# A change to a kernel

A Trainium2 kernel in raw Bass. Each change is traced through the code before it is run; then its result is given, and at the end why.

## The inputs

From the reference program:

~~~python
D_MODEL = 1024
BATCH = 1
SEQ = 1024
DEPTH = 2
N_EVEN = (DEPTH + 1) // 2
N_ODD = DEPTH // 2
HEAD_DIM = 64
ATTN_HEADS = D_MODEL // (2 * HEAD_DIM)
ATTN_KV_HEADS = max(1, ATTN_HEADS // 4)
WINDOW = 128
ATTN_BLOCK = 128
SSM_D_INNER = D_MODEL // 2
SSM_HEAD_DIM = 64
SSM_HEADS = SSM_D_INNER // SSM_HEAD_DIM
SSM_GROUPS = 2
SSM_D_STATE = 128
SSM_CONV = 4
SSM_CHUNK = 128
SSM_CONV_CH = SSM_D_INNER + 2 * SSM_GROUPS * SSM_D_STATE
Q_COLS = ATTN_HEADS * HEAD_DIM
KV_COLS = ATTN_KV_HEADS * HEAD_DIM
MIX_WIDTH = Q_COLS + SSM_D_INNER
IN_COLS = Q_COLS + 2 * KV_COLS + SSM_D_INNER + SSM_CONV_CH + SSM_HEADS
CONV_CH = D_MODEL
CONV_KERNEL = 31
MOE_GROUPS = 4
MOE_EXPERTS_PER_GROUP = 8
MOE_EXPERTS = MOE_GROUPS * MOE_EXPERTS_PER_GROUP
MOE_TOP_K = 2
EXPERT_FF = D_MODEL // 2
MOE_BLOCK = 128
RMS_EPS = 1e-6
LN_EPS = 1e-5
kernel_name = 'hybrid_swa_ssd_conformer_hmoe'
~~~

The reference program's inputs, by name, type and shape:

~~~text
x: float32 [1, 1024, 1024]
mix_norm_g: float32 [1, 1024]
w_in: float32 [1, 1024, 2312]
q_norm_g: float32 [1, 64]
k_norm_g: float32 [1, 64]
attn_sinks: float32 [1, 8]
ssm_conv_w: float32 [1, 4, 1024]
ssm_conv_b: float32 [1, 1024]
ssm_dt_bias: float32 [1, 8]
ssm_a_log: float32 [1, 8]
ssm_d: float32 [1, 8]
ssm_out_norm_g: float32 [1, 512]
w_out: float32 [1, 1024, 1024]
conv_norm_g: float32 [1, 1024]
conv_w_pw1: float32 [1, 1024, 2048]
conv_b_pw1: float32 [1, 2048]
conv_w_dw: float32 [1, 31, 1024]
conv_b_dw: float32 [1, 1024]
conv_ln_g: float32 [1, 1024]
conv_ln_b: float32 [1, 1024]
conv_w_pw2: float32 [1, 1024, 1024]
conv_b_pw2: float32 [1, 1024]
moe_norm_g: float32 [2, 1024]
moe_w_group: float32 [2, 1024, 4]
moe_b_group: float32 [2, 4]
moe_w_expert: float32 [2, 1024, 32]
moe_b_expert: float32 [2, 4, 8]
moe_w_gate_up: float32 [2, 32, 1024, 1024]
moe_w_down: float32 [2, 32, 512, 1024]
~~~

## The kernel

This version passes the check below. Parts that the changes do not touch are left out, as marked.

~~~python
from contextlib import ExitStack
import math
import numpy as np
import concourse.bass as bass
import concourse.mybir as mybir
from concourse.alu_op_type import AluOpType as ALU
F32 = mybir.dt.float32
I32 = mybir.dt.int32
BF16 = mybir.dt.bfloat16
ACT = mybir.ActivationFunctionType
AX = mybir.AxisListType
P = 128
D = 1024
T = 1024
NT = T // P
KD = D // P
DH = 64
NH = 8
NKV = 2
NS = 8
DI = 512
# ... lines 22 to 38 left out
TB = 32
# ... lines 40 to 53 left out
class Link:
    def __init__(self, eng, sem, per=None):
        self.eng, self.sem, self.per, self.base, self.n = eng, sem, per, 0, 0
    def begin(self, turn):
        if self.per is not None and self.n:
            assert self.n == self.per, (self.n, self.per)
        self.base, self.n = turn * self.per, 0
    def __call__(self, ins):
        self.n += 1
        ins.then_inc(self.sem, 1)
        self.eng.wait_ge(self.sem, self.base + self.n)
G_IN, CONV_B, CONV_W, G_SSM, G_QK, ROWS = 0, 1, 2, 6, 7, 8
def at(i, n=1):
    return bass.ds(i, n)
def wait(eng, sem, value):
    if not (isinstance(value, int) and value <= 0):
# ... lines 70 to 87 left out
class Trunk:
    def __init__(self, nc, ins, out):
        self.nc, self.i, self.out = nc, ins, out
    def build(self):
        nc = self.nc
        with ExitStack() as ctx:
            self.ctx = ctx
            sb = lambda name, shape, dt=F32: ctx.enter_context(nc.sbuf_tensor(name, shape, dt))
            self.x = sb("x_res", [P, NT, D])
            self.ident = sb("ident", [P, P])
            self.upper = sb("upper", [P, P])
            self.ones = sb("ones", [P, P])
            self.mhalf = sb("mhalf", [P, 16])
            self.ps = ctx.enter_context(nc.psum_tensor("ps", [P, 8, 512], F32))
            self.rows_loaded = ctx.enter_context(nc.semaphore("rows_loaded"))
# ... lines 103 to 108 stand in the diff
            self.dma_sems = [{n: ctx.enter_context(nc.semaphore(f"{n}_{layer}")) for n in (
                "table_made", "gathered0", "gathered1", "gathered2", "stored0", "stored1", "stored2", "stored3", "stored4", "stored5",
                "over_gathered", "over_stored", "gu_loaded0", "wd_loaded0")} for layer in range(2)]
            self.w_router = [sb("w_router", [P, KD, NR])] * 2
            self.b_router = [sb("b_router", [P, NR])] * 2
            self.g_moe = [sb("g_moe", [P, KD])] * 2
            self.g_exp = [sb("g_exp", [P, KD])] * 2
            self.m_ss, self.m_rstd = sb("m_ss", [P, NT]), sb("m_rstd", [P, NT])
# ... lines 117 to 140 left out
def load_router(k, sp, n):
    I = k.i
    with k.nc.allow_non_contiguous_dma(reason="router weights and a gain by channel"):
        sp.dma_start(k.w_router[n][:, :, 0:NG], I["moe_w_group"][n].rearrange("(k p) n -> p k n", p=P)).then_inc(k.router_loaded, 16)
        sp.dma_start(k.w_router[n][:, :, NG:NR], I["moe_w_expert"][n].rearrange("(k p) n -> p k n", p=P)).then_inc(k.router_loaded, 16)
        sp.dma_start(k.g_moe[n][:], I["moe_norm_g"][n].rearrange("(k p) -> p k", p=P)).then_inc(k.router_loaded, 16)
        sp.dma_start(k.g_exp[n][:], I["moe_norm_g"][n].rearrange("(p k) -> p k", k=KD)).then_inc(k.router_loaded, 16)
        sp.dma_start(k.b_router[n][:, 0:NG], I["moe_b_group"][n].partition_broadcast(P)).then_inc(k.router_loaded, 16)
        sp.dma_start(k.b_router[n][:, NG:NR], I["moe_b_expert"][n].rearrange("g e -> (g e)").partition_broadcast(P)).then_inc(k.router_loaded, 16)
def mixer(k):
    nc, x, ident, upper, ones, mhalf, ps = k.nc, k.x, k.ident, k.upper, k.ones, k.mhalf, k.ps
    I = k.i
    with ExitStack() as ctx:
        sb = lambda name, shape, dt=F32: ctx.enter_context(nc.sbuf_tensor(name, shape, dt))
        sem = semaphores(nc, ctx)
# ... lines 156 to 161 left out
        dt_bias = sb("dt_bias", [P, NS])
        a_coef = sb("a_coef", [P, NS])
        d_skip = sb("d_skip", [P, NS])
# ... lines 165 to 168 left out
        xT = sb("m_xT", [P, KD, P])
# ... lines 170 to 175 left out
        kd = sb("kd", [P, NKV, 2, DH])
# ... lines 177 to 188 left out
        esink = sb("esink", [P, 2, 4])
        den = sb("den", [P, 2, 4])
        rden = sb("rden", [P, 2, 4])
        pT = s[:, :, :, :].rearrange("p g j k -> p g (j k)").rearrange("p g (s j q) -> p g s j q", s=2, j=4)
        t_dt = sb("t_dt", [P, 4, NS])
        dt = sb("dt", [P, 2, NS])
        a = sb("a", [P, NS])
        acum = sb("acum", [P, NS])
# ... lines 197 to 202 stand in the diff
        xde = sb("xde", [P, NS, DH])
        xskip = sb("xskip", [P, DI])
        btm = sb("btm", [P, 2 * P])
        state = sb("state", [P, NS, DH])
        y = sb("y", [P, NS, DH])
        y2 = y[:, :, :].rearrange("p h d -> p (h d)")
        sq_q, sq_k = y2, kd[:, 0, :, :].rearrange("p a d -> p (a d)")
        y_ss = sb("y_ss", [P, 1])
        y_r = sb("y_r", [P, 1])
        ycat = sb("ycat", [P, D])
        yT = sb("m_yT", [P, KD, P])
        attn_T = (yT[:, 0:4, :], ycat[:, 0:DI].rearrange("p (k t) -> p k t", k=4))
        x0_loaded, x1_loaded, x_loaded, small_loaded = sem("x0_loaded"), sem("x1_loaded"), sem("x_loaded"), sem("small_loaded")
        wq_loaded, wkv_loaded, wz_loaded, wx_loaded = [sem("wq0_loaded"), sem("wq1_loaded")], sem("wkv_loaded"), sem("wz_loaded"), [sem("wx0_loaded"), sem("wx1_loaded")]
        par_loaded, xT_loaded, xT_scaled = sem("m_par_loaded"), sem("m_xT_loaded"), sem("m_xT_scaled")
        rstd_turned, rstd_stored, rstd_spread = sem("rstd_turned"), sem("rstd_stored"), sem("rstd_spread")
        wo_loaded = sem("wo_loaded")
        consts, ident_ready, act_consts = sem("consts"), sem("ident_ready"), sem("act_consts")
# ... lines 221 to 227 stand in the diff
        pv_out, y_out, yT_ready, x_added = sem("pv_out"), sem("y_out"), sem("yT_ready"), sem("x_added")
        qk_squared, qk_summed, qk_rstd, qk_normed = sem("qk_squared"), sem("qk_summed"), sem("qk_rstd"), sem("qk_normed")
# ... lines 230 to 235 stand in the diff
        halo_ready, s_masked = sem("halo_ready"), sem("s_masked")
        v_ready, mask_ready = sem("v_ready"), sem("mask_ready")
        dve_link, act_link, pool_link = sem("dve_link"), sem("act_link"), sem("pool_link")
        waited = sem("waited")
        tile_squared, tile_rstd = sem("tile_squared"), sem("tile_rstd")
        PJ0, PJ1, TR, S4, S5, B6, B7 = 0, 1, 2, 4, 5, 6, 7
        out_banks = lambda c: {NT - 2: (PJ1, PJ0), NT - 1: (B6, B7)}.get(c, (PJ1, B7)) if isinstance(c, int) else (PJ1, B7)
        def turns(eng, turn):
# ... lines 244 to 252 left out
        def _(sp):
            tiles = I["x"].rearrange("b (c p) d -> p (b c) d", p=P)
            w = I["w_in"].rearrange("a (k p) n -> p (a k) n", p=P)
            w_q = w_in[:, :, Q0:K0].rearrange("p (h k) n -> p h k n", h=2)
            sp.dma_start(x[:, 0, :], tiles[:, 0, :]).then_inc(x0_loaded, 16)
            sp.dma_start(xT[:], I["x_turned"][0]).then_inc(xT_loaded, 16)
# ... lines 259 to 264 left out
            sp.wait_ge(hT_ready, 2)
            sp.dma_start(xT[:], I["x_turned"][1]).then_inc(xT_loaded, 16)
            for half in range(2):
                sp.dma_start(w_x[:, :, 512 * half:512 * half + 512], w[:, :, 1280 + 512 * half:1792 + 512 * half]).then_inc(wx_loaded[half], 16)
            sp.dma_start(x[:, 2:NT, :], tiles[:, 2:NT, :]).then_inc(x_loaded, 16)
            for g in range(NKV):
                sp.dma_start(w_out[DH * g:DH * g + DH, 0:4, :], I["w_out"][0, 4 * DH * g:4 * DH * g + 4 * DH, :].rearrange("(k p) n -> p k n", p=DH)).then_inc(wo_loaded, 16)
            sp.dma_start(w_out[:, 4:8, :], I["w_out"][0, DI:D, :].rearrange("(k p) n -> p k n", p=P)).then_inc(wo_loaded, 16)
            sp.wait_ge(hT_ready, 4)
            sp.dma_start(xT[:], I["x_turned"][2]).then_inc(xT_loaded, 16)
            sp.wait_ge(rstd_ready, 3)
            with nc.allow_non_contiguous_dma(reason="roots by tile"):
# ... lines 277 to 286 stand in the diff
            sp.wait_ge(x1_projected, NT)
            load_first_gate_up(k, sp, 0)
        @block.gpsimd
        def _(pool):
            link = Link(pool, pool_link)
            pool.memset(ident[:], 0.0).then_inc(consts, 1)
            pool.memset(upper[:], 1.0).then_inc(consts, 1)
            pool.memset(mhalf[:], -0.5).then_inc(consts, 1)
            pool.memset(mask[:], 0.0).then_inc(consts, 1)
            pool.wait_ge(consts, 4)
            pool.affine_select(out=ident[:], in_=ident[:], compare_op=ALU.not_equal, fill=1.0, base=0,
                               pattern=[[-1, P]], channel_multiplier=1).then_inc(ident_ready, 1)
            pool.affine_select(out=upper[:], in_=upper[:], compare_op=ALU.is_ge, fill=0.0, base=0,
# ... lines 300 to 310 left out
            aff = dict(fill=NEG, base=0, pattern=[[-1, P]], channel_multiplier=1)
# ... lines 312 to 314 left out
            seen = dict(fill=NEG, base=0, pattern=[[1, P]], channel_multiplier=-1)
# ... lines 316 to 336 left out
            def dt_and_rows(c, p):
                pool.tensor_tensor(dt[:, p, :], t_dt[:, 3, :], t_dt[:, 2, :], ALU.add).then_inc(dt_ready, 1)
                pool.wait_ge(dt_ready, c + 1)
                pool.tensor_tensor(a[:], dt[:, p, :], a_coef[:], ALU.mult).then_inc(a_ready, 1)
# ... lines 341 to 346 left out
            def turn(c, p, nxt, nxt2, it):
                link.base, link.n = c * TURN_LINKS_POOL + first, 0
                pool.wait_ge(dec_ready, c + 1)
                pool.wait_ge(cb_out, c + 1)
                pool.tensor_tensor(mt[:, 0:4, :], dec[:, 0:4, :], cbm[:, 0:1, :].to_broadcast([P, 4, P]), ALU.mult).then_inc(mt_ready, 1)
                pool.tensor_tensor(mt[:, 4:8, :], dec[:, 4:8, :], cbm[:, 1:2, :].to_broadcast([P, 4, P]), ALU.mult).then_inc(mt_ready, 1)
                pool.wait_ge(xb_out, 2 * c + 2)
                pool.tensor_tensor(xde[:], xdt[:], se[:, 1, :].unsqueeze(2).to_broadcast([P, NS, DH]), ALU.mult).then_inc(xde_ready, 1)
                if nxt2:
                    pool.wait_ge(xT_loaded, 16 * (c + 3))
                    take_wait()
# ... lines 358 to 364 stand in the diff
                    pool.tensor_copy(v[:, 1 - p, :], kvd[:, P:2 * P]).then_inc(v_ready, 1)
                if p == 0:
                    pool.wait_ge(s_out, 2 * c + 2)
                    take_wait()
                    pool.tensor_copy(mask[:, 0, P:2 * P], mask[:, 1, 0:P]).then_inc(mask_ready, 1)
                pool.wait_ge(y_squared, c + 1)
                take_wait()
                link(pool.tensor_scalar(y_r[:], y_ss[:], 1.0 / DI, RMS_EPS, ALU.mult, ALU.add))
# ... lines 373 to 381 left out
        def _(act):
            act.dma_start(par[:], I["mixer_rows"]).then_inc(par_loaded, 16)
# ... lines 384 to 390 left out
            for dst, name in ((sinks, "attn_sinks"), (dt_bias, "ssm_dt_bias"), (a_coef, "ssm_a_log"), (d_skip, "ssm_d")):
                act.dma_start(dst[:], I[name][0, :].partition_broadcast(P)).then_inc(small_loaded, 16)
            def q_evacuate(c):
                act.wait_ge(q_projected, c + 1)
                if not (isinstance(c, int) and c == 0):
                    act.wait_ge(qk_turned, c)
                act.activation(q_raw[:], ps[:, PJ0, :], ACT.Copy).then_inc(q_out, 1)
                act.wait_ge(q_out, c + 1)
                if not (isinstance(c, int) and c < 2):
                    act.wait_ge(ycat_ready, c - 1)
                act.activation(sq_q, q_raw[:], ACT.Square).then_inc(qk_squared, 1)
            def kv_evacuate(c):
                act.wait_ge(kv_projected, c + 1)
                if not (isinstance(c, int) and c == 0):
# ... lines 405 to 408 left out
                if not (isinstance(c, int) and c == 0):
                    act.wait_ge(qk_turned, c)
# ... lines 411 to 414 left out
            def x_evacuate(c, p, half):
                done, out = (x0_projected, x0_out) if half == 0 else (x1_projected, x1_out)
                bank = PJ1 if half == 0 else PJ0
                act.wait_ge(done, c + 1)
                if not (isinstance(c, int) and c == 0):
                    act.wait_ge(halo_ready, c)
                act.activation(cb[:, 4 * half:4 * half + 4, SCONV - 1:], ps[:, bank, :].rearrange("p (k t) -> p k t", k=4),
# ... lines 422 to 427 left out
            def silus(c, p):
                act.wait_ge(z_out, c + 1)
                if not (isinstance(c, int) and c == 0):
# ... lines 431 to 433 left out
                if not (isinstance(c, int) and c == 0):
                    act.wait_ge(y_done, c)
# ... lines 436 to 462 left out
            def probs_evacuate(c, g):
                act.wait_ge(probs_turned, 2 * c + g + 1)
# ... lines 465 to 467 left out
            def turn(c, p, nxt, nxt2, it):
                link.base, link.n = 2 * c + 2, 0
                if nxt:
                    q_evacuate(c + 1)
                act.wait_ge(xb_turned, c + 1)
# ... lines 473 to 477 left out
                act.activation(se[:], sm[:], ACT.Exp).then_inc(se_ready, 1)
                act.activation(dec[:], seg[:], ACT.Exp).then_inc(dec_ready, 1)
# ... lines 480 to 499 left out
        def _(dve):
            def scale_first(c):
                dve.wait_ge(xT_loaded, 16 * c + 16)
                link(dve.tensor_tensor(xT[:], xT[:], par[:, :, G_IN:G_IN + 1].to_broadcast([P, KD, P]), ALU.mult))
            def normalise(c, row):
                for half in range(2):
                    dve.tensor_tensor(hT[:, 4 * half:4 * half + 4, :], xT[:, 4 * half:4 * half + 4, :], row.to_broadcast([P, 4, P]), ALU.mult).then_inc(hT_ready, 1)
            def normalise_first(c):
                dve.wait_ge(rstd_turned, c + 1)
                normalise(c, ps[:, B6 + c, 0:P].unsqueeze(1))
            def qk_norm(c):
# ... lines 511 to 514 left out
                dve.tensor_tensor(qn[:].rearrange("p (h d) -> p h d", d=DH), q_raw[:].rearrange("p (h d) -> p h d", d=DH),
                                  qk_r[:, 0:8].unsqueeze(2).to_broadcast([P, NH, DH]), ALU.mult).then_inc(qk_normed, 1)
                for g in range(NKV):
                    ins = dve.tensor_scalar(kd[:, g, :, :], kvd[:, g * DH:(g + 1) * DH].unsqueeze(1).to_broadcast([P, 2, DH]),
# ... lines 519 to 536 left out
            link = Link(dve, dve_link)
            dve.wait_ge(par_loaded, 16)
            scale_first(0)
            normalise_first(0)
            dve.wait_ge(hT_ready, 2)
            qk_norm(0)
            scale_first(1)
            convolve(0, 0, 0)
            dve.wait_ge(x1_projected, 1)
            normalise_first(1)
            convolve(0, 0, 1)
# ... lines 548 to 554 stand in the diff
                    dve.tensor_tensor(s[:, g, 2 * b:2 * b + 2, :], ps[:, S4 + b, :].rearrange("p (j q) -> p j q", j=2),
                                      mask[:, p:p + 1, :].to_broadcast([P, 2, 2 * P]), ALU.add).then_inc(s_masked, 1)
                dve.wait_ge(s_masked, 4 * c + 2 * g + 2)
                dve.tensor_reduce(m[:, g, :], s[:, g, :, :], AX.X, ALU.max).then_inc(s_out, 1)
                dve.wait_ge(s_out, 2 * c + g + 1)
                link(dve.tensor_tensor(m[:, g, :].rearrange("p (b j) -> p b j", b=2), m[:, g, :].rearrange("p (b j) -> p b j", b=2),
                                       sinks[:, 4 * g:4 * g + 4].rearrange("p (j b) -> p b j", b=2), ALU.max))
                dve.tensor_tensor(sinkm[:, g, :].rearrange("p (b j) -> p b j", b=2), sinks[:, 4 * g:4 * g + 4].rearrange("p (j b) -> p b j", b=2),
                                  m[:, g, :].rearrange("p (b j) -> p b j", b=2), ALU.subtract).then_inc(sinkm_ready, 1)
                dve.tensor_scalar(nm[:, g, :], m[:, g, :], -1.0, None, ALU.mult).then_inc(maxed, 1)
            def normalise_probs(c, g):
# ... lines 566 to 569 left out
                dve.tensor_tensor(s[:, g, :, :], s[:, g, :, :], rden[:, g, :].unsqueeze(2).to_broadcast([P, 4, 2 * P]), ALU.mult).then_inc(normed, 1)
            def yT_evacuate(c):
                dve.wait_ge(y_turned, c + 1)
                if not (isinstance(c, int) and c == 0):
                    dve.wait_ge(o_done, 2 * c)
                dve.tensor_tensor(yT[:, 4:8, :], ps[:, TR + 1, :].rearrange("p (k t) -> p k t", k=4),
                                  par[:, 4:8, G_SSM:G_SSM + 1].to_broadcast([P, 4, P]), ALU.mult).then_inc(yT_ready, 1)
            def add_to_x(c):
                for half, bank in enumerate(out_banks(c)):
                    dve.wait_ge(o_done, 2 * c + half + 1)
                    dve.tensor_tensor(x[:, at(c), 512 * half:512 * half + 512], ps[:, bank:bank + 1, :],
                                      x[:, at(c), 512 * half:512 * half + 512], ALU.add).then_inc(x_added, 1)
# ... lines 582 to 587 stand in the diff
                    add_to_x(c - 2)
                if not (isinstance(c, int) and c == 0):
                    yT_evacuate(c - 1)
                dve.wait_ge(cb_done, c + 1)
                link(dve.tensor_copy(acum[:], ps[:, B6, 256:264]))
                dve.tensor_tensor(cbm[:], ps[:, B6, 0:256].rearrange("p (g l) -> p g l", g=2),
                                  upper[:, :].unsqueeze(1).to_broadcast([P, 2, P]), ALU.mult).then_inc(cb_out, 1)
                dve.wait_ge(xb_turned, c + 1)
                dve.wait_ge(dt_ready, c + 1)
                xs = ps[:, TR, :].rearrange("p (h d) -> p h d", d=DH)
                link(dve.tensor_tensor(xskip[:].rearrange("p (h d) -> p h d", d=DH), xs, d_skip[:].unsqueeze(2).to_broadcast([P, NS, DH]), ALU.mult))
                dve.tensor_tensor(xdt[:], xs, dt[:, p, :].unsqueeze(2).to_broadcast([P, NS, DH]), ALU.mult).then_inc(xb_out, 1)
# ... lines 600 to 614 stand in the diff
                normalise_probs(c, 0)
                if nxt:
                    qk_norm(c + 1)
                normalise_probs(c, 1)
                if nxt:
                    convolve(c + 1, 1 - p, 0)
                dve.wait_ge(pv_done, c + 1)
                if not (isinstance(c, int) and c < 2):
                    dve.wait_ge(o_done, 2 * c - 2)
                dve.tensor_copy(attn_T[p].rearrange("p (j b) t -> p b j t", b=2), ps[:, S4, :].rearrange("p (b j t) -> p b j t", b=2, j=2)).then_inc(pv_out, 1)
                dve.wait_ge(se_ready, c + 1)
                dve.wait_ge(y_done, c + 1)
                bc = lambda ap: ap.unsqueeze(2).to_broadcast([P, NS, DH])
                hd = lambda ap: ap.rearrange("p (h d) -> p h d", d=DH)
                link(dve.tensor_tensor(y[:], hd(ps[:, B6, :]), bc(se[:, 0, :]), ALU.mult))
                link(dve.tensor_tensor(state[:], state[:], bc(se[:, 2, :]), ALU.mult))
                link(dve.tensor_tensor(y[:], hd(ps[:, S5, :]), y[:], ALU.add))
                dve.tensor_tensor(state[:], hd(ps[:, B7, :]), state[:], ALU.add).then_inc(y_out, 1)
# ... lines 633 to 644 left out
                if nxt:
                    assert link.n == TURN, link.n
# ... lines 647 to 651 left out
        def _(pe):
            def project(c, p, bank, n0, n1, done):
                for j in range(KD):
                    mm = pe.matmul(ps[:, bank, 0:n1 - n0], hT[:, j, :], w_z[:, j, :] if n0 == Z0 else w_in[:, j, n0:n1], start=(j == 0), stop=(j == KD - 1))
                mm.then_inc(done, 1)
            def project_x(c, p, half, bank, done):
                for t in range(4 * half, 4 * half + 4):
                    for j in range(KD):
                        mm = pe.matmul(ps[:, bank, (t % 4) * P:(t % 4 + 1) * P], w_x[:, j, t * P:(t + 1) * P], hT[:, j, :],
# ... lines 661 to 663 left out
            def turn_rstd(c):
                pe.wait_ge(rstd_ready, c + 1)
                pe.transpose(ps[:, B6 + c, 0:P], rstd[:, c:c + 1].to_broadcast([P, P]), ident[:]).then_inc(rstd_turned, 1)
            turn_rstd(0)
            for half in range(2):
                pe.wait_ge(hT_ready, half + 1)
# ... lines 670 to 686 left out
            def scores(c, g):
# ... lines 688 to 691 left out
                mm.then_inc(scored, 1)
            def turn_probs(c, g):
                pe.wait_ge(normed, 2 * c + g + 1)
                for slot in range(2):
                    for j in range(4):
                        mm = pe.transpose(ps[:, TR + slot, j * P:(j + 1) * P], s[:, g, j, slot * P:(slot + 1) * P], ident[:])
                mm.then_inc(probs_turned, 1)
            def turn_y(c):
                pe.wait_ge(ycat_ready, c + 1)
                for j in range(4, KD):
                    mm = pe.transpose(ps[:, TR + j // 4, (j % 4) * P:(j % 4 + 1) * P], ycat[:, j * P:(j + 1) * P], ident[:])
                mm.then_inc(y_turned, 1)
            def project_part(c, p, half, j0, j1):
                bank = out_banks(c)[half]
                for j in range(j0, j1):
                    mm = pe.matmul(ps[:, bank, :], attn_T[p][:, j, :] if j < 4 else yT[:, j, :], w_out[:, j, 512 * half:512 * half + 512], start=(j == 0), stop=(j == KD - 1))
# ... lines 708 to 713 left out
                for half in range(2):
                    project_part(c, p, half, 0, KD)
            def turn(c, p, nxt, nxt2, it):
                first, second = isinstance(c, int) and c == 0, isinstance(c, int) and c < 2
                if not first:
                    pe.wait_ge(pv_out, c)
                    pe.wait_ge(y_out, c)
                pe.wait_ge(qk_normed, 2 * c + 2)
# ... lines 722 to 729 stand in the diff
                    project(c + 1, 1 - p, PJ0, Q0, K0, q_projected)
# ... lines 731 to 737 stand in the diff
                pe.wait_ge(qT_ready, 2 * c + 2)
                scores(c, 0)
                if not first:
                    pe.wait_ge(yT_ready, c)
                for t in range(6):
                    mm = pe.transpose(ps[:, TR + t // 4, (t % 4) * P:(t % 4 + 1) * P], sx[:, t, :], ident[:])
                mm.then_inc(xb_turned, 1)
                if nxt:
                    pe.wait_ge(x0_out, c + 1)
                if not second:
# ... lines 748 to 757 stand in the diff
                    pe.wait_ge(q_out, c + 2)
                    project(c + 1, 1 - p, PJ0, Z0, X0, z_projected)
                if not nxt:
                    pe.wait_ge(wo_loaded, 16 * 3)
                    pe.wait_ge(pv_out, c)
                    pe.wait_ge(yT_ready, c)
                    project_part(c - 1, 1 - p, 0, 0, KD)
                pe.wait_ge(xb_out, 2 * c + 2)
# ... lines 766 to 772 left out
                turn_probs(c, 1)
                pe.wait_ge(mt_ready, 2 * c + 2)
                for h in range(NS):
                    pe.matmul(ps[:, S5, h * DH:(h + 1) * DH], mt[:, h, :], xdt[:, h, :], start=True, stop=True)
                pe.wait_ge(s_out, 2 * c + 2)
                pe.wait_ge(v_ready, c + 1)
                pe.wait_ge(pT_ready, 4 * c + 4)
                for slot in range(2):
                    for g in range(NKV):
# ... lines 782 to 788 stand in the diff
                for g in range(2):
                    mm = pe.matmul(ps[:, B7, g * 256:(g + 1) * 256], btm[:, g * P:(g + 1) * P], xde[:, 4 * g:4 * g + 4, :].rearrange("p h d -> p (h d)"), start=True, stop=True)
                mm.then_inc(y_done, 1)
                if not nxt:
                    project_part(c - 1, 1 - p, 1, 4, KD)
                if nxt:
                    pe.wait_ge(z_out, c + 2)
                    project_x(c + 1, 1 - p, 1, PJ0, x1_projected)
                    pe.wait_ge(x0_out, c + 2)
# ... lines 798 to 809 left out
def moe(k, layer):
    nc, x, ident, upper, ones, mhalf, ps, I = k.nc, k.x, k.ident, k.upper, k.ones, k.mhalf, k.ps, k.i
# ... lines 812 to 821 left out
    with ExitStack() as ctx:
        sb = lambda name, shape, dt=F32: ctx.enter_context(nc.sbuf_tensor(f"{name}{layer}", shape, dt))
        sem = semaphores(nc, ctx, str(layer))
# ... lines 825 to 846 left out
        xT = sb("xT", [P, 2, KD, P])
# ... lines 848 to 867 left out
        both = early([P, NE, NT + 1], 1)
# ... lines 869 to 904 left out
        squared, rstd_ready, h_ready, x_turned, x_copied = sem("m_squared"), sem("m_rstd_ready"), sem("m_h_ready"), sem("m_turned"), sem("m_copied")
# ... lines 906 to 913 left out
        dve_link, pool_link = sem("m_dve_link"), sem("m_pool_link")
# ... lines 915 to 928 left out
        w_gu = I["moe_w_gate_up"][layer].rearrange("e (p k) n -> e p k n", p=P)
        w_down = I["moe_w_down"][layer].rearrange("e (p k) n -> e p k n", p=P)
        y_quarters = k.ybuf.rearrange("t (g n) -> (t g) n", g=4)
        LOGITS, TABLE, RANKS, TOTALS, SPREAD = 4, 5, 6, 7, 0
# ... lines 933 to 1035 left out
        def _(pool):
# ... lines 1037 to 1039 left out
            if not EARLY:
                pool.wait_ge(k.router_loaded, 16 * 6 * (layer + 1))
                pool.tensor_tensor(w_router[:, :, :], w_router[:, :, :], g_moe[:, :].unsqueeze(2).to_broadcast([P, KD, NR]), ALU.mult).then_inc(scaled, 1)
# ... lines 1043 to 1051 left out
            link(pool.affine_select(out=strict[:], in_=strict[:], compare_op=ALU.is_gt, fill=0.0, base=0,
                                    pattern=[[1, P]], channel_multiplier=-1))
            link(pool.iota(iota_i[:], [[1, P]], base=0, channel_multiplier=0))
            link(pool.iota(slot_ids[:], [[T, 2], [1, NT]], base=0, channel_multiplier=NT))
            link(pool.tensor_copy(eid[:], iota_i[:, 0:NE]))
            link(pool.tensor_copy(place[:, 0:FIXED], iota_i[:, 0:FIXED]))
            link(pool.iota(iota_i[:], [[TB // 2, 2], [TB, P // TB], [1, TB // 2]], base=0, channel_multiplier=0))
# ... lines 1059 to 1061 left out
            link(pool.tensor_tensor(fold[:], ident[:, 0:NE], ident[:, NE:2 * NE], ALU.add))
            for g in range(2, P // NE):
                link(pool.tensor_tensor(fold[:], fold[:], ident[:, NE * g:NE * g + NE], ALU.add))
            link(pool.memset(quarter_f[:], 0.0))
            for g in range(1, 4):
                link(pool.affine_select(out=quarter_f[:, g:g + 1], in_=ones[:, 0:1], compare_op=ALU.is_ge, fill=0.0, base=-TB * g,
# ... lines 1068 to 1070 left out
            link(pool.tensor_scalar(quarter[:], quarter[:], 4.0, None, ALU.subtract))
# ... lines 1072 to 1089 left out
            pool.tensor_tensor(V[:], M_flat, slot_next[:].unsqueeze(2).to_broadcast([P, 2 * NT, NE]), ALU.mult).then_inc(v_ready, 1)
# ... lines 1091 to 1127 left out
        def _(pe):
            def turn_x(i):
                if i - EARLY >= 2:
                    pe.wait_ge(x_copied, 2 * (i - EARLY) - 2)
                for j in range(KD):
                    mm = pe.transpose(ps[:, 2 * (i % 2) + j // 4, (j % 4) * P:(j % 4 + 1) * P], x[:, i, j * P:(j + 1) * P], ident[:])
                mm.then_inc(x_turned, 1)
            def route(i):
                pe.wait_ge(x_copied, 2 * (i - EARLY) + 2)
                for j in range(KD):
                    mm = pe.matmul(ps[:, LOGITS, i * NR:(i + 1) * NR], xT[:, i % 2, j, :], w_router[:, j, :], start=(j == 0), stop=(j == KD - 1))
# ... lines 1139 to 1165 left out
            def turn_tokens(buf, done, by_rank=True):
                for j in range(KD):
# ... lines 1168 to 1170 left out
                    mm = pe.transpose(columns, xg[:, buf, j * P:(j + 1) * P], ident[:])
# ... lines 1172 to 1177 left out
            def gate_up(n):
# ... lines 1179 to 1184 left out
                for j in range(KD):
                    for g in range(4):
                        mm = pe.matmul(ps[TB * g:TB * g + TB, GU + n % 2, 0:2 * P].rearrange("p (a f) -> p a f", a=2),
                                       xT[:, q % 2, j, TB * tl:TB * tl + TB],
# ... lines 1189 to 1212 left out
            def over(j):
# ... lines 1214 to 1217 left out
                for f in range(2 * KF):
                    for i in range(KD):
                        mm = pe.matmul(ps[:, GATE + f // KF, (f % KF) * P:(f % KF + 1) * P],
                                       wgu[OVER][:, i, :].rearrange("p (a f k) -> p a k f", a=2, k=KF)[:, f // KF, f % KF, :], xT[:, 0, i, :],
# ... lines 1222 to 1232 left out
        def _(dve):
            link = Link(dve, dve_link)
            tt, ts, stt = dve.tensor_tensor, dve.tensor_scalar, dve.scalar_tensor_tensor
            for i in range(EARLY, NT):
                dve.wait_ge(x_turned, i - EARLY + 1)
                for half in range(2):
                    dve.tensor_copy(xT[:, i % 2, 4 * half:4 * half + 4, :], ps[:, 2 * (i % 2) + half, :].rearrange("p (k t) -> p k t", k=4)).then_inc(x_copied, 1)
            by_group = lambda ap: ap.unsqueeze(2).to_broadcast([P, NT, NG])
            by_member = lambda ap: ap.unsqueeze(2).to_broadcast([P, NT, EG])
            in_tiles = lambda ap, n: ap.unsqueeze(1).to_broadcast([P, NT, n])
            in_slots = lambda ap, n: ap.unsqueeze(1).to_broadcast([P, 2 * NT, n])
            dve.wait_ge(consts, 2)
            dve.wait_ge(rstd_ready, 1)
            if EARLY:
                tt(L[:, 0:EARLY, :], L[:, 0:EARLY, :], rstd[:, 0:EARLY].unsqueeze(2).to_broadcast([P, EARLY, NR]), ALU.mult).then_inc(dve_link, 1)
                link.n += 1
            dve.wait_ge(routed, NT - EARLY)
            link(tt(L[:, EARLY:NT, :], ps[:, LOGITS, EARLY * NR:NT * NR].rearrange("p (i n) -> p i n", i=NT - EARLY),
                    rstd[:, EARLY:NT].unsqueeze(2).to_broadcast([P, NT - EARLY, NR]), ALU.mult))
# ... lines 1252 to 1254 left out
            tt(ge[:], G, by_group(gm[:]), ALU.subtract).then_inc(ge_in, 1)
# ... lines 1256 to 1259 left out
            link(tt(E[:].rearrange("p i (e g) -> p i e g", g=NG), L[:, :, NG:NR].rearrange("p i (g e) -> p i e g", g=NG),
                    go[:].unsqueeze(2).to_broadcast([P, NT, EG, NG]), ALU.mult))
            link(dve.tensor_reduce(in_group[:], E[:].rearrange("p i (e g) -> p i e g", g=NG), AX.X, ALU.add))
            for j in range(2):
# ... lines 1264 to 1268 left out
                ins = tt(M[:, j, :, :].rearrange("p i (g e) -> p i g e", g=NG), go[:].unsqueeze(3).to_broadcast([P, NT, NG, EG]),
                         met[:].unsqueeze(2).to_broadcast([P, NT, NG, EG]), ALU.mult)
                if j == 0:
                    ins.then_inc(dve_link, 1)
# ... lines 1273 to 1278 left out
            tt(ex[:], top[1][:], top[0][:], ALU.subtract).then_inc(ex_in, 1)
# ... lines 1280 to 1284 left out
            tt(rank[:], ps[:, RANKS, 0:NE * NT].rearrange("p (e i) -> p e i", i=NT), pre[:, :, 0:NT], ALU.add).then_inc(dve_link, 1)
            link.n += 1
            dve.wait_ge(dve_link, link.base + link.n)
            tt(V_rank[:, 0:NT, :], M[:, 0, :, :], rank[:].rearrange("p e i -> p i e"), ALU.mult).then_inc(dve_link, 1)
# ... lines 1289 to 1291 left out
            for j in range(2):
                tt(R[:, NT * j:NT * j + NT, :], pos_row[:, :].unsqueeze(1).to_broadcast([P, NT, P]),
                   rank_sel[:, NT * j:NT * j + NT].unsqueeze(2).to_broadcast([P, NT, P]), ALU.is_equal).then_inc(rows_ready, 1)
            link(stt(out=key[:], in0=counts, scalar=float(NE), in1=desc[:], op0=ALU.mult, op1=ALU.add))
            late = key[:, FIXED:NE]
            link(tt(cmp[:, 0:NSORT, 0:NSORT], late.unsqueeze(1).to_broadcast([P, NSORT, NSORT]), late.unsqueeze(2).to_broadcast([P, NSORT, NSORT]), ALU.is_gt))
# ... lines 1298 to 1300 left out
            def row_index(tab, q0, q1):
                ts(empty[:, q0:q1], tab, 0.0, float(PAD), ALU.is_equal, ALU.mult).then_inc(dve_link, 1)
# ... lines 1303 to 1308 left out
            for half in range(2):
                dve.tensor_copy(tabT_rows[:].rearrange("p b (g h t) -> p h b g t", h=2, t=TB // 2)[:, half, :, :, :],
                                ps[:, TABLE, half * P // 2:(half + 1) * P // 2].rearrange("p (b t) -> p b t", t=TB // 2).unsqueeze(2)
                                .to_broadcast([P, P // TB, 4, TB // 2])).then_inc(tab_ready, 1)
# ... lines 1313 to 1321 left out
            link(tt(cmp[:], eid[:, :].unsqueeze(2).to_broadcast([P, NE, NE]), place[:, :].unsqueeze(1).to_broadcast([P, NE, NE]), ALU.is_equal))
            dve.wait_ge(spread, 2)
            row_index(ps[:, TOTALS, FIXED:NE], FIXED, NE)
            link(tt(cmp[:], cmp[:], eid[:, :].unsqueeze(1).to_broadcast([P, NE, NE]), ALU.mult))
            dve.wait_ge(spread, 3)
            rows = ps[:, RANKS, 0:P // TB * NE].rearrange("p (b e) -> p b e", e=NE)
            link(ts(empty_y[:], rows, 0.0, float(PAD), ALU.is_equal, ALU.mult))
            link(stt(out=yf[:], in0=rows, scalar=4.0, in1=empty_y[:], op0=ALU.mult, op1=ALU.add))
            ts(yidx[:], yf[:], quarter[:, 0:1], None, ALU.add).then_inc(y_index, 1)
            def xT_evacuate(p, tokens, out):
                for half in range(2):
                    tt(xT[:, p, 4 * half:4 * half + 4, 0:tokens], ps[:, TRN + half, :].rearrange("p (k t) -> p k t", k=4)[:, :, 0:tokens],
                       g_exp[:, 4 * half:4 * half + 4].unsqueeze(2).to_broadcast([P, 4, tokens]), ALU.mult).then_inc(out, 1)
# ... lines 1335 to 1354 left out
            def count_overflow():
                cap = cap_e[:, FIXED:NE]
                dve.memset(cap_e[:, 0:FIXED], float(CAP[0])).then_inc(dve_link, 1)
# ... lines 1358 to 1362 left out
                link(tt(excess[:], counts, cap_e[:], ALU.subtract))
# ... lines 1364 to 1366 left out
            def place_overflow():
                link(dve.tensor_tensor_scan(incl[:], one_row[:], extra[:], 0.0, ALU.mult, ALU.add))
                link(dve.tensor_copy(n_over[:], incl[:, NE - 1:NE]))
                link(tt(cmp[:], incl[:].unsqueeze(1).to_broadcast([P, MAX_OVER, NE]), eid[:].unsqueeze(2).to_broadcast([P, MAX_OVER, NE]), ALU.is_le))
# ... lines 1371 to 1373 left out
                link(tt(shift[:], incl[:], extra[:], ALU.subtract))
                link(stt(out=shift[:], in0=shift[:], scalar=float(P), in1=cap_e[:], op0=ALU.mult, op1=ALU.subtract))
# ... lines 1376 to 1417 left out
def load_conformer_rows(k, sp):
    I = k.i
    for at0, name, n in ((0, "conv_w_dw", TAPS), (C_GAIN, "conv_norm_g", 1), (C_BA, "conv_b_pw1", 2),
                         (C_BDW, "conv_b_dw", 1), (C_LNG, "conv_ln_g", 1), (C_LNB, "conv_ln_b", 1)):
        src = I[name][0] if n == TAPS else I[name].rearrange("a (n d) -> (a n) d", d=D)
        for half in range(2):
            sp.dma_start(k.c_rows[C_ROWS * half + at0:C_ROWS * half + at0 + n, :], src[:, D // 2 * half:D // 2 * half + D // 2]).then_inc(k.rows_loaded, 16)
def conformer(k):
    nc, x, ident, mhalf, ps, I = k.nc, k.x, k.ident, k.mhalf, k.ps, k.i
# ... lines 1427 to 1451 left out
    with ExitStack() as ctx:
        sb = lambda name, shape, dt=F32: ctx.enter_context(nc.sbuf_tensor(name, shape, dt))
        sem = semaphores(nc, ctx)
# ... lines 1455 to 1499 left out
        def _(sp):
# ... lines 1501 to 1504 left out
            sp.dma_start(w_pw2[:, :, :], I["conv_w_pw2"].rearrange("a (k p) n -> p (a k) n", p=P)).then_inc(pw2_loaded, 16)
            for v in range(2, VISITS):
                sp.wait_ge(lin_done, units_to[v - 2])
                load_conformer_w(k, sp, channels_of[v], v % 2)
                if v == CT // 2:
                    load_router(k, sp, 1)
# ... lines 1511 to 1516 left out
        def _(pe):
# ... lines 1518 to 1541 left out
            def turn_conv(i):
# ... lines 1543 to 1547 left out
                for j in range(CT):
                    mm = pe.transpose(ps[:, TURN1 + j // 4, (j % 4) * P:(j % 4 + 1) * P], conv[:, j, i * P:(i + 1) * P], ident[:])
                mm.then_inc(turned1, 1)
            def turn_back(i):
# ... lines 1552 to 1555 left out
                for j in range(CT):
                    mm = pe.transpose(ps[:, TURN2 + j // 4, (j % 4) * P:(j % 4 + 1) * P], un[:, j // 2, (j % 2) * P:(j % 2 + 1) * P], ident[:])
# ... lines 1558 to 1566 left out
            def turn_rows(t, half):
# ... lines 1568 to 1574 left out
                for j in range(4):
                    mm = pe.transpose(ps[:, R_TURN, j * P:(j + 1) * P], x[:, t, (4 * half + j) * P:(4 * half + j + 1) * P], ident[:])
# ... lines 1577 to 1585 left out
            for j in range(CT // 2):
                mm = pe.transpose(ps[:, PARAM, j * 2 * C_ROWS:(j + 1) * 2 * C_ROWS], k.c_rows[0:2 * C_ROWS, j * P:(j + 1) * P], ident[0:2 * C_ROWS, 0:2 * C_ROWS])
# ... lines 1588 to 1643 left out
        def _(act):
# ... lines 1645 to 1655 left out
            def spread(i):
# ... lines 1657 to 1659 left out
                act.activation(by_stream(scale[:, i % 2, :]), in_turn(ident[:]), ACT.Copy, scale=rstd[:, i:i + 1]).then_inc(scale_ready, 1)
# ... lines 1661 to 1734 left out
        def _(pool):
# ... lines 1736 to 1743 left out
            for i in range(NT):
                pool.dma_start(x[:, i, :], I["conv_b_pw2"][0, :].partition_broadcast(P), accum_op=ALU.add).then_inc(biased, 16)
# ... lines 1746 to 1764 left out
            pool.tensor_tensor(w_router[:, :, :], w_router[:, :, :], g_moe[:, :].unsqueeze(2).to_broadcast([P, KD, NR]), ALU.mult).then_inc(r_scaled, 1)
# ... lines 1766 to 1771 left out
        def _(dve):
# ... lines 1773 to 1779 left out
            def hT_evacuate(i):
                dve.wait_ge(turned, i + 1)
                dve.tensor_tensor(hT[:, 0:4, HALF * (i // HT):HALF * (i // HT) + HALF].rearrange("p j (s t) -> p j s t", s=2)[:, :, :, P // 2 * (i % HT):P // 2 * (i % HT) + P // 2],
                                  ps[:, TURN1 + 2 * (i % 2), :].rearrange("p (j s t) -> p j s t", j=4, s=2),
                                  par[:, 0:4, C_GAIN:C_GAIN + 1].unsqueeze(3).to_broadcast([P, 4, 2, P // 2]), ALU.mult).then_inc(hT_low, 1)
# ... lines 1785 to 1821 left out
            def convolve(n):
                c, k0, k1 = PIECES[n]
                base, width = steps_to(n), k1 - k0
# ... lines 1825 to 1831 left out
                dve.tensor_tensor(dd[:, 0, low:high], odd[:, low - 1:high - 1], even[:, low:high], ALU.subtract).then_inc(tapped, 1)
                dve.tensor_tensor(dd[:, 1, low:high], odd[:, low:high], even[:, low:high], ALU.subtract).then_inc(tapped, 1)
                for q in range(PAIRS):
# ... lines 1835 to 1839 left out
                    else:
                        dve.wait_ge(tapped, base + 2 + q - 1)
# ... lines 1842 to 1844 left out
                dve.wait_ge(tapped, base + 2 + PAIRS)
# ... lines 1846 to 1848 left out
                for r in range(taps[1]):
                    for s in range(2):
                        if r < taps[s]:
                            q = r + 1 - s
                            dve.wait_ge(tapped, base + 2 + PAIRS + 1 + (2 * r + s - 1 - (r == taps[0]) if r else 0))
# ... lines 1854 to 1898 left out
def turned_layouts(inputs):
    x_turned = np.asarray(inputs["x"]).reshape(NT, P, KD, P).transpose(0, 3, 2, 1)
    rows = np.zeros((ROWS, D), np.float32)
    rows[G_IN] = np.asarray(inputs["mix_norm_g"]).reshape(D)
    rows[CONV_B] = np.asarray(inputs["ssm_conv_b"]).reshape(D)
    rows[CONV_W:CONV_W + SCONV] = np.asarray(inputs["ssm_conv_w"]).reshape(SCONV, D)
    rows[G_SSM] = np.tile(np.asarray(inputs["ssm_out_norm_g"]).reshape(DI), 2)
    rows[G_QK, 0:P] = np.tile(np.asarray(inputs["q_norm_g"]).reshape(DH), 2)
    rows[G_QK, P:2 * P] = np.tile(np.asarray(inputs["k_norm_g"]).reshape(DH), 2)
    return {"x_turned": x_turned, "mixer_rows": rows.reshape(ROWS, KD, P).transpose(2, 1, 0)}
def kernel(**inputs):
# ... lines 1910 to 1913 left out
    for name, a in list({n: inputs[n] for n in INPUTS}.items()) + list(turned_layouts(inputs).items()):
        a = np.ascontiguousarray(a)
        arrays[f"in_{name}"] = a
        aps[name] = nc.dram_tensor(f"in_{name}", a.shape, mybir.dt.from_np(a.dtype), kind="ExternalInput").ap()
    out = nc.dram_tensor("out", (1, T, D), F32, kind="ExternalOutput").ap()
# ... lines 1919 to 1921 left out
~~~

## The check

Each version is built for the chip and then run in the instruction-level simulator with its race detector on. The run must end, and the outputs must be finite and agree with the reference within bounds. A version can fail by a data race, a semaphore race, a deadlock, NaN or inf, wrong values, a read of memory that it has not written, or a refusal by the build. The simulator fills memory that was never written with NaN and refuses most reads of bytes that still belong to an earlier tile.

## Change 1, to the kernel above

~~~diff
--- before.py
+++ after.py
@@ -103,6 +103,7 @@
             self.router_loaded = ctx.enter_context(nc.semaphore("router_loaded"))
             self.w_loaded = [ctx.enter_context(nc.semaphore(f"w_loaded{p}_")) for p in range(2)]
             self.rstd_rows = nc.dram_tensor("rstd_by_tile", (NT, P), F32).ap()
+            self.decay_rows = nc.dram_tensor("decay_rows", (2, NS, P), F32).ap()
             self.token_slot = nc.dram_tensor("token_slot", (MAX_OVER * P, 1), I32).ap()
             self.hbuf = nc.dram_tensor("h_rows", (T, D), F32).ap()
             self.ybuf = nc.dram_tensor("y_rows", (2 * T, D), F32).ap()
@@ -197,6 +198,8 @@
         sm = sb("sm", [P, 3, NS])
         se = sb("se", [P, 3, NS])
         seg = sb("seg", [P, NS, P])
+        rows = seg
+        acum_T = sb("acum_T", [NS, P])
         dec = mt = seg
         cbm = sb("cbm", [P, 2, P])
         xdt = sb("xdt", [P, NS, DH])
@@ -221,7 +224,7 @@
         x_squared, rstd_ready, hT_ready = sem("x_squared"), sem("rstd_ready"), sem("hT_ready")
         qk_turned, q_projected, kv_projected = sem("qk_turned"), sem("q_proj"), sem("kv_proj")
         z_projected, x0_projected, x1_projected = sem("z_proj"), sem("x0_proj"), sem("x1_proj")
-        xb_turned, cb_done, scored, rows_done, probs_turned = sem("xb_turned"), sem("cb_done"), sem("scored"), sem("rows_done"), sem("probs_turned")
+        xb_turned, cb_done, scored, probs_turned = sem("xb_turned"), sem("cb_done"), sem("scored"), sem("probs_turned")
         pv_done, y_done, y_turned, o_done = sem("pv_done"), sem("y_done"), sem("y_turned"), sem("o_done")
         q_out, kv_out, z_out, x0_out, x1_out = sem("q_out"), sem("kv_out"), sem("z_out"), sem("x0_out"), sem("x1_out")
         qT_ready, xb_out, cb_out, s_out, rows_out, pT_ready = sem("qT_ready"), sem("xb_out"), sem("cb_out"), sem("s_out"), sem("rows_out"), sem("pT_ready")
@@ -230,6 +233,7 @@
         maxed, sinkm_ready, probs_ready, esink_ready = sem("maxed"), sem("sinkm_ready"), sem("probs_ready"), sem("esink_ready")
         se_ready, den_ready, normed = sem("se_ready"), sem("den_ready"), sem("normed")
         t_dt_ready, soft_ready, dt_ready, a_ready = sem("t_dt_ready"), sem("soft_ready"), sem("dt_ready"), sem("a_ready")
+        acum_kept, rows_stored, rows_spread = sem("acum_kept"), sem("rows_stored"), sem("rows_spread")
         seg_ready, dec_ready, mt_ready, xde_ready = sem("seg_ready"), sem("dec_ready"), sem("mt_ready"), sem("xde_ready")
         conv_done, sx_ready, zs_ready = sem("conv_done"), sem("sx_ready"), sem("zs_ready")
         y2_ready, y_squared, y_rstd, ycat_ready = sem("y2_ready"), sem("y_squared"), sem("y_rstd"), sem("ycat_ready")
@@ -277,10 +281,18 @@
                 sp.dma_start(k.rstd_rows.rearrange("n p -> p n")[:, 2:NT], rstd[:, 2:NT]).then_inc(rstd_stored, 16)
             sp.wait_ge(rstd_stored, 16)
             sp.dma_start(rstd_rows[:, 2:NT, :].rearrange("p n t -> p (n t)"), k.rstd_rows[2:NT, :].rearrange("n p -> (n p)").partition_broadcast(P)).then_inc(rstd_spread, 16)
-            load_router(k, sp, 0)
-            for c in range(3, NT):
-                sp.wait_ge(hT_ready, 2 * c)
-                sp.dma_start(xT[:], I["x_turned"][c]).then_inc(xT_loaded, 16)
+            for c in range(NT):
+                sp.wait_ge(acum_kept, c + 1)
+                sp.dma_start(k.decay_rows[c % 2], acum_T[:]).then_inc(rows_stored, 16)
+                sp.wait_ge(rows_stored, 16 * c + 16)
+                if c:
+                    sp.wait_ge(y_done, c)
+                sp.dma_start(rows[:, :, :].rearrange("p h l -> p (h l)"), k.decay_rows[c % 2].rearrange("h l -> (h l)").partition_broadcast(P)).then_inc(rows_spread, 16)
+                if 1 <= c < NT - 2:
+                    sp.wait_ge(hT_ready, 2 * c + 4)
+                    sp.dma_start(xT[:], I["x_turned"][c + 2]).then_inc(xT_loaded, 16)
+                if c == 1:
+                    load_router(k, sp, 0)
             sp.wait_ge(z_projected, NT)
             load_first_down(k, sp, 0)
             sp.wait_ge(x0_projected, NT)
@@ -358,7 +370,7 @@
                     pool.tensor_tensor(xT[:], xT[:], par[:, :, G_IN:G_IN + 1].to_broadcast([P, KD, P]), ALU.mult).then_inc(xT_scaled, 1)
                 if nxt:
                     qk_rstd_and_dt(c + 1)
-                    pool.wait_ge(rows_done, c + 1)
+                    pool.wait_ge(cb_done, c + 1)
                     dt_and_rows(c + 1, 1 - p)
                     pool.wait_ge(pv_done, c + 1)
                     take_wait()
@@ -548,7 +560,7 @@
             halo(0, 0)
             dve.wait_ge(small_loaded, 16 * 4)
             dve.wait_ge(rstd_spread, 16)
-            BEFORE, TURN = link.n, 15
+            BEFORE, TURN = link.n, 14
             def scores(c, p, g):
                 dve.wait_ge(scored, 2 * c + g + 1)
                 for b in range(2):
@@ -582,6 +594,9 @@
             def turn(c, p, nxt, nxt2, it):
                 link.base, link.n = c * TURN + BEFORE, 0
                 dve.wait_ge(qk_turned, c + 1)
+                if not (isinstance(c, int) and c == 0):
+                    dve.wait_ge(rows_stored, 16 * c)
+                dve.tensor_copy(acum_T[:], ps[0:NS, S5, 2 * P:3 * P]).then_inc(acum_kept, 1)
                 dve.tensor_scalar(qT[:], ps[:, S4, :].rearrange("p (j q) -> p j q", j=4), par[:, 0, G_QK:G_QK + 1], DH ** -0.5, ALU.mult, ALU.mult).then_inc(qT_ready, 1)
                 dve.tensor_scalar(kT[:, :, p, :], ps[:, S5, 0:256].rearrange("p (j q) -> p j q", j=2), par[:, 1, G_QK:G_QK + 1], None, ALU.mult).then_inc(qT_ready, 1)
                 if not (isinstance(c, int) and c < 2):
@@ -600,15 +615,11 @@
                 if p == 0:
                     dve.wait_ge(mask_ready, it + 1)
                 scores(c, p, 0)
-                dve.wait_ge(rows_done, c + 1)
-                for g, bank in ((0, B7), (1, B6)):
-                    rows = ps[:, bank, :].rearrange("p (h l) -> p h l", h=4)
-                    dve.tensor_copy(sm[:, 2, 4 * g:4 * g + 4].unsqueeze(2), rows[:, :, P - 1:P]).then_inc(dve_link, 1)
-                    for h in range(4):
-                        dve.tensor_scalar(seg[:, 4 * g + h, :], rows[:, h, :], acum[:, 4 * g + h:4 * g + h + 1], 0.0,
-                                          ALU.subtract, ALU.min).then_inc(rows_out, 1)
-                link.n += 2
-                dve.wait_ge(dve_link, link.base + link.n)
+                dve.wait_ge(rows_spread, 16 * (c + 1))
+                link(dve.tensor_copy(sm[:, 2, :].unsqueeze(2), rows[:, :, P - 1:P]))
+                for h in range(NS):
+                    dve.tensor_scalar(seg[:, h, :], rows[:, h, :], acum[:, h:h + 1], 0.0, ALU.subtract, ALU.min).then_inc(rows_out, 1)
+                dve.wait_ge(rows_out, 8 * (c + 1))
                 link(dve.tensor_copy(sm[:, 0, :], acum[:]))
                 dve.tensor_tensor(sm[:, 1, :], sm[:, 2, :], acum[:], ALU.subtract).then_inc(seg_ready, 1)
                 scores(c, p, 1)
@@ -722,8 +733,9 @@
                 for j in range(4):
                     pe.transpose(ps[:, S4, j * P:(j + 1) * P], qn[:, j * P:(j + 1) * P], ident[:])
                 for g in range(NKV):
-                    mm = pe.transpose(ps[:, S5, g * P:(g + 1) * P], kd[:, g, :, :].rearrange("p a d -> p (a d)"), ident[:])
-                mm.then_inc(qk_turned, 1)
+                    pe.transpose(ps[:, S5, g * P:(g + 1) * P], kd[:, g, :, :].rearrange("p a d -> p (a d)"), ident[:])
+                pe.wait_ge(a_ready, c + 1)
+                pe.matmul(ps[0:NS, S5, 2 * P:3 * P], a[:], upper[:], start=True, stop=True).then_inc(qk_turned, 1)
                 if nxt:
                     pe.wait_ge(x1_out, c + 1)
                     pe.wait_ge(hT_ready, 2 * c + 4)
@@ -731,7 +743,6 @@
                 if not first:
                     turn_y(c - 1)
                 pe.wait_ge(sx_ready, c + 1)
-                pe.wait_ge(a_ready, c + 1)
                 for g in range(2):
                     pe.matmul(ps[:, B6, g * P:(g + 1) * P], sx[:, 4 + g, :], sx[:, 6 + g, :], start=True, stop=True)
                 pe.matmul(ps[:, B6, 256:264], upper[:], a[:], start=True, stop=True).then_inc(cb_done, 1)
@@ -748,10 +759,6 @@
                     pe.wait_ge(x_added, 2 * c - 2)
                 if nxt:
                     project(c + 1, 1 - p, PJ1, K0, Z0, kv_projected)
-                pe.wait_ge(cb_out, c + 1)
-                for h in range(NS):
-                    mm = pe.transpose(ps[:, B7 if h < 4 else B6, (h % 4) * P:(h % 4 + 1) * P], acum[:, h:h + 1].to_broadcast([P, P]), ident[:])
-                mm.then_inc(rows_done, 1)
                 pe.wait_ge(s_out, 2 * c + 1)
                 scores(c, 1)
                 if nxt:
@@ -782,7 +789,6 @@
                         mm = pe.matmul(ps[DH * g:DH * g + DH, S4, :], v[:, slot, g * DH:(g + 1) * DH], pT[:, g, slot, :, :].rearrange("p j q -> p (j q)"),
                                        start=(slot == 0), stop=(slot == 1))
                 mm.then_inc(pv_done, 1)
-                pe.wait_ge(rows_out, 8 * c + 8)
                 for g in range(2):
                     pe.matmul(ps[:, B6, g * 256:(g + 1) * 256], sx[:, 6 + g, :], state[:, 4 * g:4 * g + 4, :].rearrange("p h d -> p (h d)"), start=True, stop=True)
                 pe.wait_ge(xde_ready, c + 1)
~~~

### Trace

Step 1. Hunks in order.
- New DRAM tensor `decay_rows` (2, NS, P).
- `rows = seg` (so rows, seg, dec and mt share bytes) and new SBUF `acum_T` [8, 128].
- Semaphore `rows_done` removed; `acum_kept`, `rows_stored`, `rows_spread` added.
- SP: one loop over eight tiles stores `acum_T`, broadcasts into `rows`, reloads `xT` (tiles 3..7), and loads the router at c == 1.
- Pool: the wait before `dt_and_rows(c + 1)` moves from `rows_done` to `cb_done`.
- DVE: `TURN` 15 to 14; a copy of `ps[0:NS, S5, 256:384]` into `acum_T`; seg is computed from SBUF rows.
- PE: a new matmul in S5 carries `qk_turned`; `a_ready` is waited for earlier; the eight transposes into B7/B6, the `cb_out` wait and the `rows_out` wait go.

Step 2. Does the new matmul give the right rows? `pe.matmul(ps[0:NS, S5, 2 * P:3 * P], a[:], upper[:])` has K=128, M=8, N=128 and yields sum over s of a[s,h]·upper[s,l]. The kept `matmul(ps[:, B6, 256:264], upper[:], a[:])` yields the same sum at [l,h]. One is the transpose of the other. The output is 512 bytes inside one bank, on partitions 0..7, in fp32, which is legal.

Step 3. Does `start=True` in S5 harm the two kd transposes at columns 0:256? It clears written bits, not data, as the Trainium skill's PSUM page states, and nothing accumulates onto those columns. They stay readable.

Step 4. Is S5 free when written in turn c? PE has waited `pv_out, c` and `y_out, c`. The DVE read of S5 for y is linked before `y_out`. The next overwrite is `scores(c, 0)`, behind `qT_ready, 2c+2`. The `acum_T` copy stands before both `qT_ready` instructions on DVE, whose queue is strict FIFO. The count 2c+2 therefore follows the copy.

Step 5. Can the earlier `a_ready` wait close a cycle? PE turn 0 needs a(0), made in the prelude. PE turn c needs a_ready c+1, incremented by Pool turn c-1 in `dt_and_rows(c)`. Before it, the printed lines of that Pool turn wait on dec_ready c, cb_out c, xb_out 2c, xT_loaded 16(c+2) and now cb_done c. All belong to turn c-1, and xT_loaded comes from SP iteration c-1, or for c=1 from the three loads before the loop. Nothing there comes from PE turn c.

Step 6. Is `a` overwritten too soon? Both readers, the S5 matmul and the B6 matmul carrying `cb_done`, are in PE order with `cb_done` last. Matmuls complete in program order, so `cb_done, c+1` covers both. The acum transposes that `rows_done` covered no longer exist, so `acum` has no PE reader. Lines 341 to 346, after the Pool helper, are left out; the printed helper writes `dt[:, 1-p]` and `a`. The former's last DVE reader, in turn c-1, precedes the `xb_out` already waited for.

Step 7. `acum_T` reuse. c=0: no wait, and the copy increments acum_kept to 1. SP stores, rows_stored becomes 16. c=1: DVE waits 16 before overwriting; c=7 waits 112. Each store has finished reading by then. The copy writes all [8,128] elements before the first store.

Step 8. DRAM slots. SP waits `rows_stored, 16c+16` before the broadcast read, as the DMA page requires for a read after a write. Slot c % 2 is rewritten at c=2 while broadcast 0 might be in flight? The store waits acum_kept 3, from DVE turn 2; DVE turn 0 already waited rows_spread 16. At c=7, DVE turn 5 waited 96. Ordered. The same chain keeps only one DMA outstanding on each semaphore, so no partial counts mix.

Step 9. Broadcast into `rows`, which is also `mt`. For c>=1 SP waits `y_done, c`. In PE turn c-1 the S5 matmuls reading mt precede the B7 matmul that increments y_done, so they are complete. Pool's reads of dec ended before mt_ready, which PE had waited for. At c=7 the wait is 7. Shapes: the source is 1024 elements broadcast over 128 partitions, and the destination is [128, 1024].

Step 10. In-place seg. DVE waits `rows_spread, 16(c+1)`, copies column 127 into `sm[:, 2, :]` and links, so it has completed before the overwrite. Each h writes seg[:, h, :] from exactly the same addresses, with `acum` as a pointer scalar whose writer was linked. Then `rows_out, 8(c+1)`: 8 for c=0, 64 for c=7. Eight increments per turn remain. ACT starts on seg_ready, after that wait.

Step 11. Link count. The old block added two increments by `link.n += 2`; the new one adds a single link: 15 - 2 + 1 = 14. `acum_kept` and `rows_out` are not links. This agrees with `assert link.n == TURN`.

Step 12. Removed PE `cb_out` wait: can the state product overwrite B6 while DVE reads it? Before that matmul PE waits `mt_ready, 2c+2`, and Pool raised it only after `cb_out, c+1`. The acum copy was linked ahead of cb_out. The removed `rows_out` wait guarded only rows in PSUM, which are gone.

Step 13. B7 next. The first write in turn c is now the btm/xde product. Its earlier reader `add_to_x(c - 2)` is covered by the kept `x_added, 2c-2`. The earlier state add is covered by `y_out, c`. In turn 0 the B7 rstd row was read by `normalise_first(1)`, ahead on DVE of the ops PE waits for.

Step 14. xT order. At c=1 SP waits hT_ready 6 and loads tile 3; at c=5 it waits 14 and loads tile 7. The old condition was the same, 2·tile. Pool turn c wants 16(c+3): turn 0 wants 48, met by the three loads before the loop; turn 1 wants 64, from iteration 1. The prelude brings hT_ready to 4, so hT_ready 2c+4 is expected from turn c-1; the normalising line in the DVE turn is left out, but PE turn c waits the same count mid-turn. No circle appears: iteration c needs acum_kept c+1 and y_done c, both obtainable before Pool's request.

Step 15. Router load at c == 1 still makes six increments of 16 on buffers the mixer's printed lines do not touch. The late weight loads move later, which weakens no order. SBUF grows by 512 bytes; the total cannot be formed from the printed lines. Semaphores grow by two.

Step 16. Weighing. No printed line leaves an access unordered or a count unreachable. The riskiest new access is the broadcast DMA into `rows`, the same bytes as `mt`; `sp.wait_ge(y_done, c)` closes it, with `rows_spread` on the reader side. What remains is left-out aliases and the SBUF total. The forecast is a pass.

Verdict before the run: it passes the check (chance of passing: 84 in 100).

### Result

The version passed the check. It also gave the right result on a Trainium2 chip.

## Why change 1 passed

A near version failed with a data race:

~~~text
PsumBankConflict: PSUM bank conflict (core 0): PE WRITE(ps) and the earlier DVE READ(ps) both use PSUM bank 5, partitions 0-31, and nothing orders them: the earlier instruction is DVE instruction #47 and engine PE is only synchronized with DVE instructions through #46.
Prior Instruction I-918 : DVE TensorCopy out=[dt.float32@acum_T_set:[[128, 8], [1, 128]]] in=[dt.float32@ps_set+2816:[[4096, 8], [1, 128]]]  update:S[acum_kept]++1
[cut]
~~~

From that version to this one:

~~~diff
--- before.py
+++ after.py
@@ -595,9 +595,9 @@
                 link.base, link.n = c * TURN + BEFORE, 0
                 dve.wait_ge(qk_turned, c + 1)
-                dve.tensor_scalar(qT[:], ps[:, S4, :].rearrange("p (j q) -> p j q", j=4), par[:, 0, G_QK:G_QK + 1], DH ** -0.5, ALU.mult, ALU.mult).then_inc(qT_ready, 1)
-                dve.tensor_scalar(kT[:, :, p, :], ps[:, S5, 0:256].rearrange("p (j q) -> p j q", j=2), par[:, 1, G_QK:G_QK + 1], None, ALU.mult).then_inc(qT_ready, 1)
                 if not (isinstance(c, int) and c == 0):
                     dve.wait_ge(rows_stored, 16 * c)
                 dve.tensor_copy(acum_T[:], ps[0:NS, S5, 2 * P:3 * P]).then_inc(acum_kept, 1)
+                dve.tensor_scalar(qT[:], ps[:, S4, :].rearrange("p (j q) -> p j q", j=4), par[:, 0, G_QK:G_QK + 1], DH ** -0.5, ALU.mult, ALU.mult).then_inc(qT_ready, 1)
+                dve.tensor_scalar(kT[:, :, p, :], ps[:, S5, 0:256].rearrange("p (j q) -> p j q", j=2), par[:, 1, G_QK:G_QK + 1], None, ALU.mult).then_inc(qT_ready, 1)
                 if not (isinstance(c, int) and c < 2):
                     add_to_x(c - 2)
@@ -617,9 +617,8 @@
                 scores(c, p, 0)
                 dve.wait_ge(rows_spread, 16 * (c + 1))
-                dve.tensor_copy(sm[:, 2, :].unsqueeze(2), rows[:, :, P - 1:P]).then_inc(dve_link, 1)
+                link(dve.tensor_copy(sm[:, 2, :].unsqueeze(2), rows[:, :, P - 1:P]))
                 for h in range(NS):
                     dve.tensor_scalar(seg[:, h, :], rows[:, h, :], acum[:, h:h + 1], 0.0, ALU.subtract, ALU.min).then_inc(rows_out, 1)
-                link.n += 1
-                dve.wait_ge(dve_link, link.base + link.n)
+                dve.wait_ge(rows_out, 8 * (c + 1))
                 link(dve.tensor_copy(sm[:, 0, :], acum[:]))
                 dve.tensor_tensor(sm[:, 1, :], sm[:, 2, :], acum[:], ALU.subtract).then_inc(seg_ready, 1)
~~~

The place where the near version broke is bank S5. The new matmul puts the decay row sums in `ps[0:NS, S5, 2 * P:3 * P]`, DVE copies them to `acum_T`, and `scores(c, 0)` then lets PE write bank 5 again. Before that write PE waits for `pe.wait_ge(qT_ready, 2 * c + 2)`, not for `acum_kept`.

In this version the copy stands before both instructions that raise `qT_ready`. DVE is strict FIFO, so the count 2c+2 also covers the copy.

In the near version the copy came after them. The message names it: `DVE TensorCopy` into `acum_T_set` from `ps_set+2816`, which is 5·512+256, with PE synchronized only through #46 while the copy is #47. Instruction #46 is likely the kT `tensor_scalar`, the last to raise `qT_ready`, and the PE write is likely the first score matmul into bank 5; the message does not name these. The second hunk, which links the `sm` copy and waits for `rows_out`, touches only SBUF operands and has no part in this message; it was not run apart from the first.

The deciding rule comes from the message: a PE write and a DVE read of one bank and partition range need an order. The PSUM page states the same per bank and quadrant, so disjoint columns give no safety.

The broadcast into `rows` is held by `sp.wait_ge(y_done, c)`; removing that wait is not run.

The trace in hindsight. Step 4 decided it: it placed the copy before both `qT_ready` increments, exactly what the near version lacked. Step 16 ranked the broadcast into `rows` as riskiest, while the near run failed at S5, which step 4 had already closed. Recounted: 15−2+1 = 14 links, `rows_out` 8 to 64, `rows_stored` 112 at c=7, two semaphores more. Steps 13 and 14 leaned in part on left-out lines (the output projection's place, the normalising line), and step 15 could not form the SBUF total; the pass settles these for the check.

To carry over. When a new reader of a PSUM bank is added, find the semaphore count the bank's next writer waits for and check that the new read is issued before the compute instruction on its engine that raises that count, even if the columns differ.
